# A change to a kernel

A Trainium2 kernel in Tile. Each change is traced through the code before it is run; then its result is given, and at the end why.

## The inputs

From the reference program:

~~~python
D_MODEL = 1024
BATCH = 1
SEQ = 1024
DEPTH = 2
GRID_W = 64
CTX_LEN = 256
N_MIXERS = 2
N_A = (DEPTH + N_MIXERS - 1) // N_MIXERS
N_B = DEPTH // N_MIXERS
LAST_CTX_READER = (DEPTH - 1) - ((DEPTH - 1) % N_MIXERS)
ALPHA = (2 * DEPTH) ** 0.25
BETA = (8 * DEPTH) ** -0.25
GLA_HEADS = 4
GLA_DK = D_MODEL // 2
GLA_DV = D_MODEL
GLA_DK_HEAD = GLA_DK // GLA_HEADS
GLA_DV_HEAD = GLA_DV // GLA_HEADS
GLA_RANK = 16
GLA_GATE_NORM = 16.0
GLA_CHUNK = GRID_W
GLA_Q_SCALE = GLA_DK_HEAD ** -0.5
GLA_CTX_COLS = GLA_DK + GLA_DV + 2 * GLA_RANK
GLA_IN = GLA_CTX_COLS + GLA_DK + GLA_DV
GM_WIDTH = 3 * D_MODEL
GM_GROUPS = 4
GM_CHUNK = 128
GM_ROWS_PER_CHUNK = GM_CHUNK // GRID_W
FFN_HIDDEN = -(-8 * D_MODEL // (3 * 256)) * 256
kernel_name = 'hybrid_gla_gmlp_prefix_dit'
_drawn_inputs = setup_inputs
def setup_inputs(seed: int = 0) -> dict:
    key = jax.random.key(seed)
    ks = jax.random.split(key, 24)
    D = D_MODEL
    def nrm(k, shape, s):
        return jax.random.normal(k, shape, jnp.float32) * s
    return {
        'x': nrm(ks[0], (BATCH, SEQ, D), 1.0),
        'c': nrm(ks[1], (BATCH, D), 1.0),
        'ctx': nrm(ks[2], (BATCH, CTX_LEN, D), 1.0),
        'c_ctx': nrm(ks[3], (D,), 1.0),
        'mod_w': nrm(ks[4], (DEPTH, D, 6 * D), 0.5 * D ** -0.5),
        'mod_b': nrm(ks[5], (DEPTH, 6 * D), 0.02),
        'ln_g': 1.0 + nrm(ks[6], (DEPTH, 2, D), 0.02),
        'ln_b': nrm(ks[7], (DEPTH, 2, D), 0.02),
        'gla_w_in': nrm(ks[8], (N_A, D, GLA_IN), D ** -0.5),
        'gla_w_decay': nrm(ks[9], (N_A, 2, GLA_RANK, GLA_DK), GLA_RANK ** -0.5),
        'gla_b_decay': 1.0 + nrm(ks[10], (N_A, 2, GLA_DK), 0.1),
        'gla_norm_g': 1.0 + nrm(ks[11], (N_A, GLA_DV_HEAD), 0.02),
        'gla_w_out': nrm(ks[12], (N_A, GLA_DV, D), BETA * GLA_DV ** -0.5),
        'gm_w_in': nrm(ks[13], (N_B, D, 2 * GM_WIDTH), D ** -0.5),
        'gm_ln_g': 1.0 + nrm(ks[14], (N_B, GM_WIDTH), 0.02),
        'gm_ln_b': nrm(ks[15], (N_B, GM_WIDTH), 0.02),
        'gm_w_s': nrm(ks[16], (N_B, GM_GROUPS, GM_CHUNK, GM_CHUNK), GM_CHUNK ** -0.5),
        'gm_b_s': 1.0 + nrm(ks[17], (N_B, GM_CHUNK, GM_GROUPS), 0.02),
        'gm_w_out': nrm(ks[18], (N_B, GM_WIDTH, D), BETA * GM_WIDTH ** -0.5),
        'ffn_w_gate': nrm(ks[19], (DEPTH, D, FFN_HIDDEN), D ** -0.5),
        'ffn_w_up': nrm(ks[20], (DEPTH, D, FFN_HIDDEN), D ** -0.5),
        'ffn_w_down': nrm(ks[21], (DEPTH, FFN_HIDDEN, D), BETA * FFN_HIDDEN ** -0.5),
    }
def setup_inputs(seed=0):
    import zlib
    import numpy as np
    out = dict(_drawn_inputs(seed))
    spreads = {}
    factors = {'ctx': 6.738,
     'c_ctx': 8.0,
     'mod_b': 4.215,
     'gla_w_decay': 4.64,
     'gla_b_decay': 8.0,
     'gla_norm_g': 39.487,
     'gm_ln_g': 47.88,
     'gm_ln_b': 50.073,
     'gm_b_s': 51.106}
    for name, (base, spread) in spreads.items():
        noise = np.random.default_rng([zlib.crc32(name.encode()), seed]).standard_normal(out[name].shape)
        drawn = base * np.exp(spread * noise) if base else spread * noise
        out[name] = __import__('jax').numpy.asarray(drawn.astype(out[name].dtype))
    for name, factor in factors.items():
        out[name] = (out[name] * factor).astype(out[name].dtype)
    return out
~~~

## The kernel

This version passes the check below. Parts that the changes do not touch are left out, as marked.

~~~python
import math
from contextlib import ExitStack
import concourse.bass as bass
import concourse.tile as tile
from concourse import mybir
from concourse._compat import with_exitstack
F32 = mybir.dt.float32
F32R = mybir.dt.float32r
U32 = mybir.dt.uint32
NOSYNC = mybir.DependencyInfo(mybir.DependencyClass.NoSync, mybir.DependencyReason.DATA)
AF = mybir.ActivationFunctionType
ALU = mybir.AluOpType
P = 128
D = 1024
NF = D // P
T = 1024
NT = T // P
LC = 256
NH = 4
DKH = 128
DVH = 256
RANK = 16
GATE_NORM = 16.0
CTX_COLS = 512 + 1024 + 32
HID = 2816
NHID = HID // P
GMW = 3072
NGM = GMW // P
GMG = 4
DEPTH = 2
ALPHA = (2 * DEPTH) ** 0.25
Q_SCALE = DKH ** -0.5
LN_EPS = 1e-5
RMS_EPS = 1e-6
NPOOL = 2
MID = 4
FB = 4
BG = 2
EARLY = 4
OGB = [[0, 1], [2, 3, 4], [5, 6, 7]]
# ... lines 41 to 50 left out
):
    nc = tc.nc
    V = nc.vector
    S = nc.scalar
    G = nc.gpsimd
    PSUM = bass.MemoryType.PSUM
    DRAM = bass.MemoryType.DRAM
    cp = ctx.enter_context(tc.tile_pool(name="cp", bufs=1))
    rp = ctx.enter_context(tc.tile_pool(name="rp", bufs=4))
    wp = ctx.enter_context(tc.tile_pool(name="wp", bufs=8))
    zp = ctx.enter_context(tc.tile_pool(name="zp", bufs=33))
    sp = ctx.enter_context(tc.tile_pool(name="sp", bufs=8))
    kp = ctx.enter_context(tc.tile_pool(name="kp", bufs=6))
    tpool = ctx.enter_context(tc.tile_pool(name="tp", bufs=10))
    pm = ctx.enter_context(tc.tile_pool(name="pm", bufs=4, space=PSUM))
    pa = ctx.enter_context(tc.tile_pool(name="pa", bufs=4, space=PSUM))
    dr = ctx.enter_context(tc.tile_pool(name="dr", bufs=1, space=DRAM))
    cnt = [0]
    def nm(s):
        cnt[0] += 1
        return f"{s}_{cnt[0]}"
    def R(shape=(P, D), dt=F32):
        return rp.tile(list(shape), dt, tag="r", name=nm("raw"))
    def W(shape, dt=F32R):
        return wp.tile(list(shape), dt, tag="w", name=nm("w"))
    def Z(shape=(P, D), dt=F32, name="z"):
        return zp.tile(list(shape), dt, tag="z", name=nm(name))
    def SS(shape=(P, 512), dt=F32, name="s"):
        return sp.tile(list(shape), dt, tag="s", name=nm(name))
    def KK(shape=(P, P), dt=F32, name="k"):
        return kp.tile(list(shape), dt, tag="k", name=nm(name))
    def TT(n=8, name="t"):
        return tpool.tile([P, n], F32, tag="t", name=nm(name))
    def PM(shape=(P, 512)):
        return pm.tile(list(shape), F32, tag="pm", name=nm("pm"))
    def PA(shape=(P, 512)):
        return pa.tile(list(shape), F32, tag="pa", name=nm("pa"))
    def f32(ap):
        return ap.bitcast(F32)
    def sub_lo(lo, src, hi):
        V.tensor_tensor(out=lo, in0=src, in1=f32(hi), op=ALU.subtract)
    def mm3(ps, lhs, rhs, first, last):
        nc.tensor.matmul(ps, lhsT=lhs[0], rhs=rhs[0], start=first, stop=False)
        nc.tensor.matmul(ps, lhsT=lhs[0], rhs=rhs[1], start=False, stop=False)
        nc.tensor.matmul(ps, lhsT=lhs[1], rhs=rhs[0], start=False, stop=last)
    def mmf(ps, lhsT, rhs, first=True, last=True):
        nc.tensor.matmul(ps, lhsT=lhsT, rhs=rhs, start=first, stop=last)
    cst_t = cp.tile([P, 3 * P], F32, name="cst_t")
    nc.sync.dma_start(cst_t, cst)
    ident = cst_t[:, 0:P]
    diag2 = cst_t[:, P:2 * P]
    ones = cst_t[:, 2 * P:3 * P]
    msk_t = cp.tile([P, P], U32, name="msk_t")
# ... lines 104 to 114 left out
    cols0 = cp.tile([P, 34], F32, name="cols0")
    cols1 = cp.tile([P, 80], F32, name="cols1")
    ps = PA()
    nc.tensor.transpose(ps[:, 0:34], vec0[0:34, :], ident[0:34, 0:34])
    S.activation(cols0[:, 0:16].rearrange("p (f w) -> p f w", w=2),
                 ps[:, 0:16].rearrange("p (w f) -> p f w", w=2), AF.Silu)
    V.tensor_copy(cols0[:, 16:34], ps[:, 16:34])
    ps = PA()
    nc.tensor.transpose(ps[:, 0:80], vec1[0:80, :], ident[0:80, 0:80])
    V.tensor_copy(cols1, ps[:, 0:80])
    norm_col = cols0[:, 16:18]
    def ada_acc(i, n):
# ... lines 127 to 129 left out
        for kt in range(NF):
# ... lines 131 to 133 left out
            if kt == 0:
                V.tensor_scalar(acc, raw, sc, None, op0=ALU.mult)
                V.tensor_tensor(out=acc[0:1, :], in0=acc[0:1, :], in1=brow[0:1, :], op=ALU.add)
            else:
                V.scalar_tensor_tensor(acc, raw, sc, acc, op0=ALU.mult, op1=ALU.add)
            if kt < NF - 1:
                yield
        return acc
    box = {}
    pending = []
    def background(steps):
        for _ in range(steps):
            if not pending:
                return
            try:
                next(pending[0])
            except StopIteration:
                pending.pop(0)
    def ada_col(acc, dst):
        ps = PA()
        for f in range(NF):
            mmf(ps[:, f:f + 1], acc[:, f * P:(f + 1) * P], ones[:, 0:1])
        V.tensor_copy(dst, ps[:, 0:NF])
    def ada_row(key, i, n):
        acc = yield from ada_acc(i, n)
        d = dr.tile([1, D], F32, name="row_" + key)
        for hh in range(2):
            sl = slice(hh * 512, (hh + 1) * 512)
            ps = PA()
            mmf(ps, ones, acc[:, sl])
            row = SS(name="grow")
            S.copy(row[0:1, :], ps[0:1, :])
            nc.sync.dma_start(d[:, sl], row[0:1, :])
        box[key] = d[0, :]
        yield
    def col_tile(name):
        return cp.tile([P, NF], F32, name=name)
    def next_cols(key, i, s, li, n_sh, n_sc):
        Sc, Bc = col_tile("S" + key), col_tile("B" + key)
        ada_col((yield from ada_acc(li, n_sh)), Bc)
        yield
        ada_col((yield from ada_acc(li, n_sc)), Sc)
        V.tensor_scalar(Sc, Sc, 1.0, None, op0=ALU.add)
        t = TT(name="lb")
        o = 48 + (i * 2 + s) * 8
        V.tensor_tensor(out=t[:, 0:NF], in0=cols1[:, o:o + 8], in1=Sc, op=ALU.mult)
        V.tensor_tensor(out=Bc, in0=Bc, in1=t[:, 0:NF], op=ALU.add)
        V.tensor_scalar(Sc, Sc, 1.0 / ALPHA, None, op0=ALU.mult)
        box[key] = (Sc, Bc)
        yield
    S0 = [col_tile("S0a"), col_tile("S0c")]
    B0 = [col_tile("B0a"), col_tile("B0c")]
    for n in range(2):
        rows, sums = PM(), Z((P, 2, 512), name="ada")
        for kt in range(NF):
            raw = R()
            nc.sync.dma_start(raw, mod_w[0, kt * P:(kt + 1) * P, n * D:(n + 1) * D])
            mmf(rows[0:2, :], cols0[:, 2 * kt:2 * kt + 2], raw[:, 0:512], kt == 0, kt == NF - 1)
            for cond in range(2):
                sc = cols0[:, 2 * kt + cond:2 * kt + cond + 1]
                if kt == 0:
                    V.tensor_scalar(sums[:, cond, :], raw[:, 512:1024], sc, None, op0=ALU.mult)
                else:
                    V.scalar_tensor_tensor(sums[:, cond, :], raw[:, 512:1024], sc, sums[:, cond, :],
                                           op0=ALU.mult, op1=ALU.add)
        mrow = SS(name="mrow")
        S.copy(mrow[0:2, :], rows[0:2, :])
        ps = PA((P, NF, 2))
        for f in range(4):
            nc.tensor.transpose(ps[:, f, :], mrow[0:2, f * P:(f + 1) * P], ident[0:2, 0:2])
            for cond in range(2):
                mmf(ps[:, 4 + f, cond:cond + 1], sums[:, cond, f * P:(f + 1) * P], ones[:, 0:1])
        for cond in range(2):
            V.tensor_tensor(out=(B0, S0)[n][cond], in0=ps[:, :, cond], in1=cols0[:, 18 + n * 8:26 + n * 8], op=ALU.add)
            if n == 1:
                V.tensor_scalar(S0[cond], S0[cond], 1.0, None, op0=ALU.add)
    def new_a(half):
        return [[Z((P, 2, 512), F32R, "a") for _ in range(4)] for _ in range(2)]
    def make_a(src, Sc, Bc, dst, n):
        w = n * P
        for f in range(NF):
            ps = PA((P, w))
            for t in range(n):
                nc.tensor.transpose(ps[:, t * P:(t + 1) * P], src[t][:, f * P:(f + 1) * P], ident)
            av = SS((P, w), name="av")
            S.activation(av, ps, AF.Identity, scale=Sc[:, f:f + 1], bias=Bc[:, f:f + 1])
            hi, lo = dst(f)
            V.tensor_copy(hi, av)
            sub_lo(lo, av, hi)
    A = [None, None]
    def a_dst(half):
        return lambda f: (A[half][0][f // 2][:, f % 2, :], A[half][1][f // 2][:, f % 2, :])
    def a_rhs(kt, half):
        return [A[half][p][kt // 2][:, kt % 2, :] for p in range(2)]
    def a_lhs(kt, t):
        o = (t % 4) * P
        return [A[t // 4][p][kt // 2][:, kt % 2, o:o + P] for p in range(2)]
    def a_dst2(tp):
        half, o = tp // 2, (tp % 2) * 256
        return lambda f: tuple(A[half][p][f // 2][:, f % 2, o:o + 256] for p in range(2))
    def load2(src, tp):
        ts = []
        for t in range(2):
            xt = Z(name="xt")
            nc.sync.dma_start(xt, src[0, (tp * 2 + t) * P:(tp * 2 + t + 1) * P, :])
            ts.append(xt)
        return ts
    def make_x(tp):
        if tp % 2 == 0:
            A[tp // 2] = new_a(tp // 2)
        make_a(load2(x, tp), S0[0], B0[0], a_dst2(tp), 2)
    AC = [[None] * 2 for _ in range(2)]
    def make_ctx():
        for p in range(2):
            for g in range(2):
                AC[p][g] = Z((P, 4, LC), F32R, "ac")
        make_a(load2(ctx_in, 0), S0[1], B0[1], lambda f: (AC[0][f // 4][:, f % 4, :], AC[1][f // 4][:, f % 4, :]), 2)
    def ac_rhs(kt):
        return [AC[p][kt // 4][:, kt % 4, :] for p in range(2)]
    def ac_lhs(kt, t):
        return [AC[p][kt // 4][:, kt % 4, t * P:(t + 1) * P] for p in range(2)]
    def w_col(w, c0):
        raw = R((P, NF, P))
        nc.sync.dma_start(raw, w[:, c0:c0 + P].rearrange("(k p) c -> p k c", p=P))
        hi, lo = W((P, NF, P)), W((P, NF, P))
        S.copy(hi, raw)
        sub_lo(lo, raw, hi)
        return hi, lo
    def w_blk(w, c0):
        his, los = [], []
        for g in range(2):
            raw = R((P, 4, 256))
            nc.sync.dma_start(
                raw, w[g * 512:(g + 1) * 512, c0:c0 + 256].rearrange("(k p) c -> p k c", p=P))
            hi, lo = W((P, 4, 256)), W((P, 4, 256))
            S.copy(hi, raw)
            sub_lo(lo, raw, hi)
            his.append(hi)
            los.append(lo)
        return lambda kt: [his[kt // 4][:, kt % 4, :], los[kt // 4][:, kt % 4, :]]
    def w_down(w, j, grow, after=None, early=False):
        raw = Z(name="wraw") if early else R()
        load = nc.sync.dma_start(raw, w[j * P:(j + 1) * P, :])
        if early:
            queue_after(load, after)
        G.tensor_tensor(out=raw, in0=raw, in1=grow, op=ALU.mult)
        hi, lo = Z(dt=F32R, name="wd"), Z(dt=F32R, name="wd") if early else W((P, D))
        queue_after(S.copy(hi, raw), after)
        sub_lo(lo, raw, hi)
        return hi, lo
    def queue_after(ins, after):
        if after is not None:
            tc.add_manual_dep(ins.ins, after.ins.name, NOSYNC, reason="slot order")
        return ins
    def proj_col(ps, w, rhs):
        for kt in range(NF):
            mm3(ps, [w[0][:, kt, :], w[1][:, kt, :]], rhs(kt), kt == 0, kt == NF - 1)
    def proj_tok(ps, wb, lhs):
        for kt in range(NF):
            mm3(ps, lhs(kt), wb(kt), kt == 0, kt == NF - 1)
    w_in = gla_w_in[0]
    v_d = dr.tile([T, D], F32, name="v_d")
    r_d = dr.tile([T, D], F32, name="r_d")
    pending += [next_cols("SB1", 0, 0, 0, 3, 4), ada_row("g1", 0, 2), ada_row("g2", 0, 5)]
    later = [next_cols("SB2", 0, 1, 1, 0, 1), ada_row("g3", 1, 2), next_cols("SB3", 1, 0, 1, 3, 4), ada_row("g4", 1, 5)]
    pending += later[:EARLY]
    for rb in range(NH):
        wb = w_blk(w_in, CTX_COLS + 512 + rb * 256)
        for tpair in range(NT // 2):
            if rb == 0:
                make_x(tpair)
            ps = PM((P, 2, 256))
            for q in range(2):
                proj_tok(ps[:, q, :], wb, lambda kt: a_lhs(kt, tpair * 2 + q))
            rt = SS((P, 2, 256), name="rt")
            silu_i = S.activation(rt, ps, AF.Silu)
# ... lines 310 to 314 left out
    def load_set(name, after):
        pre = S.preload_act_table_set(name)
        tc.add_manual_dep(pre.ins, after.ins.name, NOSYNC, reason="table set")
        return pre
    def after_set(ins, pre):
        tc.add_manual_dep(ins.ins, pre.ins.name, NOSYNC, reason="table set")
        return ins
    expln = load_set("natural_log_exp_and_others", silu_i)
    raw = R((P, NF, 32))
    nc.sync.dma_start(raw, w_in[:, 1536:1568].rearrange("(k p) c -> p k c", p=P))
    wa = [W((P, NF, 4, 32)), W((P, NF, 4, 32))]
    for g in range(4):
        S.copy(wa[0][:, :, g, :], raw)
        sub_lo(wa[1][:, :, g, :], raw, wa[0][:, :, g, :])
    AS = Z((P, T), F32R, "AS")
    ASC = cp.tile([P, LC], F32R, name="ASC")
    def stack(dst, ps, n):
        S.copy(dst[0:96, :], ps[0:96, :])
        V.tensor_tensor(out=dst[64:96, :], in0=ps[64:96, :], in1=f32(dst[64:96, :]), op=ALU.subtract)
        V.tensor_copy(dst[96:128, :], one_rows[96:128, 0:n])
# ... lines 335 to 337 left out
    for half in range(2):
        ps = PM()
        proj_col(ps, wa_v, lambda kt: a_rhs(kt, half))
        stack(AS[:, half * 512:(half + 1) * 512], ps, 512)
    WS = Z((P, 2, 512), F32R, "WS")
    wraw = R((P, 2, 512))
    V.memset(wraw, 0.0)
    for d in range(2):
# ... lines 346 to 348 left out
        for r0 in (96, 97):
            nc.sync.dma_start(wraw[r0:r0 + 1, d, :], gla_b_decay[0, d:d + 1, :])
    S.copy(WS, wraw)
    wlo = W((P, 2, 512))
    sub_lo(wlo, wraw, WS)
    V.tensor_copy(WS[32:64], f32(wlo[32:64]))
    V.tensor_scalar(wraw[96:128], f32(wlo[96:128]), ident[96:128, 97:98], None, op0=ALU.mult)
    V.scalar_tensor_tensor(WS[96:128], f32(WS[96:128]), ident[96:128, 96:97], wraw[96:128],
                           op0=ALU.mult, op1=ALU.add)
    raw = R()
    nc.sync.dma_start(raw, tri)
    TR = Z((P, D), F32R, "TR")
    V.tensor_copy(TR, raw)
    TF = TR[:, 0:512]
    TFK = TR[:, 382:512]
    TBB = TR[:, 640:1024]
    TBK = TR[:, 512:642]
    KQ = {}
    def qk_proj(c0, scale, key, half, ctile=None):
        tiles = KQ.setdefault(key, [None] * 4)
        for q in range(2):
            tiles[half * 2 + q] = Z((P, NH, 256), name=key)
        for h in range(NH):
            w = w_col(w_in, c0 + h * P)
            ps = PM()
            proj_col(ps, w, lambda kt: a_rhs(kt, half))
            for q in range(2):
                dst = tiles[half * 2 + q][:, h, :]
                src = ps[:, q * 256:(q + 1) * 256]
                if q:
                    S.activation(dst, src, AF.Copy, scale=scale)
                else:
                    V.tensor_scalar(dst, src, scale, None, op0=ALU.mult)
            if ctile is not None:
                ps = PM((P, LC))
                proj_col(ps, w, ac_rhs)
                S.copy(ctile[:, h, :], ps)
            yield
    def v_proj(half, with_ctx):
        for vb in range(NH):
            wb = w_blk(w_in, 512 + vb * 256)
            for tpair in range(half * 2, half * 2 + 2):
                ps = PM((P, 2, 256))
                for q in range(2):
                    proj_tok(ps[:, q, :], wb, lambda kt: a_lhs(kt, tpair * 2 + q))
                vt = SS((P, 2, 256), name="vt")
                S.copy(vt, ps)
                nc.sync.dma_start(
                    v_d[tpair * 256:(tpair + 1) * 256, vb * 256:(vb + 1) * 256].rearrange(
                        "(q p) c -> p q c", p=P), vt)
                yield
            if with_ctx:
                ps = PM((P, 2, 256))
                for q in range(2):
                    proj_tok(ps[:, q, :], wb, lambda kt: ac_lhs(kt, q))
                S.copy(VC[vb // 2][:, vb % 2], ps)
                yield
    def kq(key, t, h0, h1):
        o = (t % 2) * P
        return KQ[key][t // 2][:, h0:h1, o:o + P]
    kc = Z((P, NH, LC), name="kc")
    VC = [Z((P, 2, 2, 256), name="vc") for _ in range(2)]
    for _ in qk_proj(0, 1.0, "k", 1, kc):
        background(BG)
    ps = PM((P, LC))
    proj_col(ps, wa_v, ac_rhs)
    stack(ASC, ps, LC)
    for _ in v_proj(1, True):
        background(BG)
    def gates(d, stk, o):
        ps = PM()
        mmf(ps, stk[:, o:o + P], WS[:, d, :])
        u = SS(name="u")
        S.activation(u, ps, AF.Abs)
        after_set(S.activation(u, u, AF.Exp, scale=-1.0), expln)
        S.activation(u, u, AF.Ln, bias=1.0)
        V.scalar_tensor_tensor(u, ps, 0.0, u, op0=ALU.min, op1=ALU.subtract)
        g = Z((P, 2, 512), F32R, "g")
        S.copy(g[:, 0, :], u)
        sub_lo(g[:, 1, :], u, g[:, 0, :])
        return g
    def cums(ps, g, h, tmat):
        nc.tensor.matmul(ps, lhsT=g[:, 0, h * P:(h + 1) * P], rhs=tmat, start=True, stop=False)
        nc.tensor.matmul(ps, lhsT=g[:, 1, h * P:(h + 1) * P], rhs=tmat, start=False, stop=True)
    def kst_update(d, g, kview, vview, s_old, s_new):
        tmat, e0, dl = ((TFK, 2, 1), (TBK, 0, 128))[d]
        for hp in range(2):
            ps = PA((P, 2, 130))
            for q in range(2):
                cums(ps[:, q, :], g, hp * 2 + q, tmat)
            ek = Z((P, 1024))
            E = ek[:, 0:260].rearrange("p (q c) -> p q c", q=2)
            after_set(S.activation(E, ps, AF.Exp), expln)
            ks = ek[:, 260:516].rearrange("p (q c) -> p q c", q=2)
            V.tensor_tensor(out=ks, in0=kview(hp * 2, hp * 2 + 2), in1=E[:, :, e0:e0 + P], op=ALU.mult)
            pt = PA((P, 2, P))
            for q in range(2):
                nc.tensor.transpose(pt[:, q, :], ks[:, q, :], ident)
            kt_ = ek[:, 516:772].rearrange("p (q c) -> p q c", q=2)
            S.copy(kt_, pt)
            po = PA((P, 2, 256))
            for q in range(2):
                mmf(po[:, q, :], kt_[:, q, :], vview(hp * 2 + q))
            if s_old is None:
                V.tensor_copy(s_new[:, hp * 2:hp * 2 + 2, :], po)
            else:
                for q in range(2):
                    h = hp * 2 + q
                    V.scalar_tensor_tensor(s_new[:, h, :], s_old[:, h, :], E[:, q, dl:dl + 1],
                                           po[:, q, :], op0=ALU.mult, op1=ALU.add)
            yield
    S_ctx = [None, None]
    Sb = [None] * NT
    gb = {}
    def state():
        return Z((P, NH, 256), name="S")
    def context_chain():
        for d in (1, 0):
            st = None
            for ti in ((0, 1), (1, 0))[d]:
                g = gates(d, ASC, ti * P)
                new = state()
                yield from kst_update(
                    d, g, lambda h0, h1: kc[:, h0:h1, ti * P:(ti + 1) * P],
                    lambda h: VC[h // 2][:, h % 2, ti, :], st, new)
                st = new
            S_ctx[d] = st
        Sb[NT - 1] = S_ctx[1]
        gb[NT - 1] = gates(1, AS, (NT - 1) * P)
    def backward(ts):
        for t in ts:
            vt = Z(name="vt")
            nc.sync.dma_start(vt, v_d[t * P:(t + 1) * P, :])
            if t > 1:
                gb[t - 1] = gates(1, AS, (t - 1) * P)
            Sb[t - 1] = state()
            yield from kst_update(1, gb.pop(t), lambda h0, h1: kq("k", t, h0, h1),
                                  lambda h: vt[:, h * 256:(h + 1) * 256], Sb[t], Sb[t - 1])
    def interleave(chain, work):
        chain, work = chain_of(chain), chain_of(work)
        while True:
            a = next(chain, chain)
            b = next(work, chain)
            background(BG)
            if a is chain and b is chain:
                break
    def chain_of(gens):
        for g in gens:
            yield from g
    interleave([context_chain(), backward(range(NT - 1, 3, -1))],
               [qk_proj(CTX_COLS, Q_SCALE, "q", 1), qk_proj(0, 1.0, "k", 0), v_proj(0, False)])
    interleave([backward(range(3, 0, -1))], [qk_proj(CTX_COLS, Q_SCALE, "q", 0)])
    background(99)
    def rstd(ss, n, scale, eps, sqrt=False):
        v = TT(name="var")[:, 0:n]
        V.tensor_scalar(v, ss, scale, eps, op0=ALU.mult, op1=ALU.add)
        y = TT(name="y")[:, 0:n]
        if sqrt:
            S.activation(y, v, AF.Sqrt)
            V.reciprocal(y, y)
        else:
            S.activation(y, v, AF.Ln)
            S.activation(y, y, AF.Exp, scale=-0.5)
        w = TT(name="nw")[:, 0:n]
        V.tensor_tensor(out=w, in0=y, in1=y, op=ALU.mult)
        V.tensor_tensor(out=w, in0=w, in1=v, op=ALU.mult)
        V.tensor_scalar(w, w, -0.5, 1.5, op0=ALU.mult, op1=ALU.add)
        V.tensor_tensor(out=y, in0=y, in1=w, op=ALU.mult)
        return y
    OG = [Z(name="ogt") for _ in range(NT)]
    NS = NT * NH
    St = {0: S_ctx[0]}
    tok, heads = {}, {}
    def stage0(t):
        tk = tok[t] = {"g": [gates(0, AS, t * P), gates(1, AS, t * P)]}
        tk["v"] = R()
        nc.sync.dma_start(tk["v"], v_d[t * P:(t + 1) * P, :])
        tk["r"] = R()
        nc.sync.dma_start(tk["r"], r_d[t * P:(t + 1) * P, :])
    def stage1(n):
        t, h = divmod(n, NH)
        g = tok[t]["g"]
        pf = PM()
        cums(pf, g[0], h, TF)
        pb = PM((P, 384))
        cums(pb, g[1], h, TBB)
        E = W((P, 8, P), F32)
        S.activation(E[:, 0:4, :], pf.rearrange("p (a c) -> p a c", c=P), AF.Exp)
        S.activation(E[:, 4:7, :], pb.rearrange("p (a c) -> p a c", c=P), AF.Exp)
        qh = kq("q", t, h, h + 1)
        kh = kq("k", t, h, h + 1)
        Q = W((P, 8, P), F32)
        box["F"] = V.tensor_tensor(out=Q[:, 0:4:2, :], in0=E[:, 0:4:2, :], in1=qh.to_broadcast([P, 2, P]), op=ALU.mult)
        V.tensor_tensor(out=Q[:, 1:4:2, :], in0=E[:, 1:4:2, :], in1=kh.to_broadcast([P, 2, P]), op=ALU.mult)
        V.tensor_tensor(out=Q[:, 4:6, :], in0=E[:, 4:6, :], in1=qh.to_broadcast([P, 2, P]), op=ALU.mult)
        V.tensor_tensor(out=Q[:, 6:7, :], in0=E[:, 6:7, :], in1=kh, op=ALU.mult)
        heads[n] = {"E": E, "Q": Q}
    def stage2(n):
        hd = heads[n]
        Q = hd["Q"]
        px = PA((P, 3, P))
        mmf(px[:, 0, :], Q[:, 1, :], Q[:, 0, :])
        mmf(px[:, 1, :], Q[:, 6, :], Q[:, 5, :])
        nc.tensor.transpose(px[:, 2, :], Q[:, 3, :], ident)
        X = hd["X"] = KK(name="X")
        V.tensor_tensor(out=X, in0=px[:, 0, :], in1=diag2, op=ALU.mult)
        V.copy_predicated(X, msk_t, px[:, 1, :])
        kT = hd["kT"] = KK(name="kT")
        S.copy(kT, px[:, 2, :])
    def stage3(n):
        t, h = divmod(n, NH)
        hd, tk = heads.pop(n), tok[t]
        if h == 0:
            tk["ssq"] = TT(name="ssq")
            if t < NT - 1:
                St[t + 1] = Z((P, NH, 256), name="S")
        if h % 2 == 0:
            tk["po"] = PA((P, 2, 256))
        vt, po = tk["v"], tk["po"]
        vh = vt[:, h * 256:(h + 1) * 256]
        oh = po[:, h % 2, :]
        mmf(oh, hd["Q"][:, 2, :], St[t][:, h, :], True, False)
        mmf(oh, hd["Q"][:, 4, :], Sb[t][:, h, :], False, False)
        mmf(oh, hd["X"], vh, False, True)
        if t < NT - 1:
            pst = PA((P, 256))
            mmf(pst, hd["kT"], vh)
            V.scalar_tensor_tensor(St[t + 1][:, h, :], St[t][:, h, :], hd["E"][:, 2, P - 1:P], pst,
                                   op0=ALU.mult, op1=ALU.add)
        junk = SS((P, 256), name="junk")
        S.activation(junk, oh, AF.Square, accum_out=tk["ssq"][:, h:h + 1])
        if h % 2 == 1:
            y = rstd(tk["ssq"][:, h - 1:h + 1], 2, 1.0 / DVH, RMS_EPS)
            for q in range(2):
                hh = h - 1 + q
                V.scalar_tensor_tensor(OG[t][:, hh * 256:(hh + 1) * 256], po[:, q, :], y[:, q:q + 1],
                                       tk["r"][:, hh * 256:(hh + 1) * 256], op0=ALU.mult, op1=ALU.mult)
    def row_tile(src, scale, after=None):
        row = Z(name="row")
        if scale == 1.0:
            queue_after(nc.sync.dma_start(row, src.partition_broadcast(P)), after)
            return row
        raw = R()
        nc.sync.dma_start(raw, src.partition_broadcast(P))
        queue_after(S.activation(row, raw, AF.Copy, scale=scale), after)
        return row
    def og_weights(fs):
        return [w_down(gla_w_out[0], f, box["g1t"], None, fs[0] == 0) for f in fs]
    stage0(0)
    for n in range(NS + 2):
        if n == NS - FB:
            box["g1t"] = row_tile(box["g1"], 1.0)
            box["wd0"] = og_weights(OGB[0])
        if n % NH == 0 and n // NH + 1 < NT:
            stage0(n // NH + 1)
        if n < NS:
            stage1(n)
# ... lines 606 to 609 left out
    def down_tok(t, lhs, wds):
        res = []
        for ch in range(2):
            ps = PA()
            n = len(wds)
            for j in range(n):
                mm3(ps, lhs(j, t), [w[:, ch * 512:(ch + 1) * 512] for w in wds[j]], j == 0, j == n - 1)
            res.append(ps)
        return res
    def add_acc(acc, pss):
        for ch in range(2):
            sl = slice(ch * 512, (ch + 1) * 512)
            V.tensor_tensor(out=acc[:, sl], in0=acc[:, sl], in1=pss[ch], op=ALU.add)
    def stats_tok(acc):
        st = kp.tile([P, 2, 6], F32, tag="st", name=nm("st"))
        for ch in range(2):
            V.bn_stats(out=st[:, ch, :], in_=acc[:, ch * 512:(ch + 1) * 512])
        mv = TT(name="mv")
        V.bn_aggr(out=mv[:, 0:2], in_=st)
        return mv[:, 0:1], rstd(mv[:, 1:2], 1, 1.0, LN_EPS, True)
    TI = {"T2": (0, 0), "T1": (0, 1), "T3": (1, 0), "T4": (1, 1)}
    TB = [None, None]
    def make_t(src, Sc, Bc, half):
# ... lines 633 to 636 left out
        for f in range(4):
            bs = []
            for g in range(2):
                ff = g * 4 + f
                ps = PA()
                for t in range(4):
                    nc.tensor.transpose(ps[:, t * P:(t + 1) * P], src[t][:, ff * P:(ff + 1) * P], ident)
                bv = SS(name="bv")
                S.activation(bv, ps, AF.Identity, scale=Sc[:, ff:ff + 1], bias=Bc[:, ff:ff + 1])
# ... lines 646 to 652 left out
            def split(dst, v, e):
                S.copy(dst[0], v)
                e.tensor_tensor(out=dst[1], in0=v, in1=f32(dst[0]), op=ALU.subtract)
            fo = f % 2
# ... lines 657 to 660 left out
    def t_op(i, kt, half, p):
        b11, b2, tt = TB[half]
        if i == "B11":
            return b11[p][:, kt, :]
        if i in ("B21", "B22"):
            o = 0 if i == "B21" else 256
            return b2[p][kt // 2][:, kt % 2, o:o + 256]
        m, w = TI[i]
        return tt[p][m][kt // 2][:, w, kt % 2, :]
    PROD = [("A11", "B11", 0), ("S2", "T2", 1), ("S1", "T1", 2), ("A12", "B21", 0),
            ("S3", "T3", 1), ("S4", "B22", 2), ("A22", "T4", 1)]
    def w_ops(blk, split):
        a11, a12, a21, a22, s3 = blk
        sub, add = ALU.subtract, ALU.add
        yield split(a11)
        G.tensor_tensor(out=s3, in0=a11, in1=a21, op=sub)
        V.tensor_tensor(out=a21, in0=a21, in1=a22, op=add)
        V.tensor_tensor(out=a11, in0=a21, in1=a11, op=sub)
        yield split(a11)
        yield split(a21)
        yield split(a12)
        G.tensor_tensor(out=a12, in0=a12, in1=a11, op=sub)
        yield split(s3)
        yield split(a12)
        yield split(a22)
    def run_units(units):
        ops = list(units[0][0]())
        yield
        for n, (_, product, accs, hs, use) in enumerate(units):
            nxt = units[n + 1][0]() if n + 1 < len(units) else None
            xs = accs()
            x1, x2, x3 = xs
            r, new, spare = {}, [], []
            def piece(k, like):
                if hs is None or len(hs) == 2:
                    r[k] = [SS(name=k) for _ in like]
                else:
                    if not spare:
                        t = SS(name=k)
                        spare.extend([t[:, 256:512], t[:, 0:256]])
                    r[k] = [spare.pop()]
                return zip(r[k], like)
            for m, (_, i, x) in enumerate(PROD):
                product(xs[x], ops[m], i, m < 3)
                if m == 0:
                    for d, q in piece("p1", x1):
                        box["p1"] = S.copy(d, cut(q, hs))
                elif m == 1 or m == 4:
                    for (d, q), p in zip(piece("u2" if m == 1 else "u3", x2), r["p1"]):
                        V.tensor_tensor(out=d, in0=p, in1=cut(q, hs), op=ALU.add)
                elif m == 2:
                    for d, q in piece("e", x3):
                        S.copy(d, cut(q, hs))
                if nxt is not None:
                    new.append(next(nxt))
            ops = new
            use(xs, r)
            yield
    def cut(t, hs):
        if hs is None or len(hs) == 2:
            return t
        return t[:, hs[0] * 256:hs[0] * 256 + 256]
    def unit_col(w, c0, hs, use):
        def operands():
            raws = []
            for g in range(2):
                raw = R((P, 4, 256))
                nc.sync.dma_start(
                    raw, w[g * 512:(g + 1) * 512, c0:c0 + 256].rearrange("(k p) c -> p k c", p=P))
                raws.append(raw)
            s3 = SS((P, 4, P), name="s3")
            return w_ops((raws[0][:, :, 0:P], raws[1][:, :, 0:P], raws[0][:, :, P:256], raws[1][:, :, P:256], s3),
                         split)
        def split(src):
            op = W((P, 2, 4, P))
            S.copy(op[:, 0], src)
            sub_lo(op[:, 1], src, op[:, 0])
            return op
        def product(ps, op, i, first):
            for h in hs:
                o = ps[0][:, h * 256:(h + 1) * 256]
                for kt in range(4):
                    for n, (a, b) in enumerate(((0, 0), (0, 1), (1, 0))):
                        nc.tensor.matmul(o, lhsT=op[:, a, kt, :], rhs=t_op(i, kt, h, b),
                                         start=first and h == hs[0] and kt == 0 and n == 0, stop=kt == 3 and n == 2,
                                         skip_group_check=True)
        return operands, product, lambda: ([PM()], [PM()], [PA()]), hs, use
    def halves(t, hs, w):
        return t.rearrange("p (h w t) -> p h w t", h=len(hs), w=2)[:, :, w, :]
    def h3(t, hs):
        return cut(t, hs).rearrange("p (h t) -> p h t", t=256)
    def r3(t):
        return t.rearrange("p (h t) -> p h t", t=256)
    def act_blocks(func, ga, gb, xs, r, hs):
        S.activation(halves(ga, hs, 0), h3(xs[0][0], hs), func)
        V.tensor_tensor(out=halves(gb, hs, 0), in0=r3(r["p1"][0]), in1=h3(xs[1][0], hs), op=ALU.add)
        last = G.tensor_tensor(out=halves(gb, hs, 1), in0=r3(r["u3"][0]), in1=r3(r["e"][0]), op=ALU.add)
        V.tensor_tensor(out=halves(ga, hs, 1), in0=r3(r["u2"][0]), in1=h3(xs[2][0], hs), op=ALU.add)
        S.activation(halves(ga, hs, 1), halves(ga, hs, 1), func)
        S.activation(gb, gb, func)
        return last
    def mul_blocks(ga, gb, xs, r, hs):
        def mul(e, dst, in1):
            e.tensor_tensor(out=dst, in0=dst, in1=in1, op=ALU.mult)
        mul(V, halves(ga, hs, 0), h3(xs[0][0], hs))
        for k, x, g, w in (("p1", 1, gb, 0), ("u2", 2, ga, 1)):
            t = r[k][0]
            V.tensor_tensor(out=t, in0=t, in1=cut(xs[x][0], hs), op=ALU.add)
            mul(V, halves(g, hs, w), r3(t))
        t = r["u3"][0]
        G.tensor_tensor(out=t, in0=t, in1=r["e"][0], op=ALU.add)
        mul(G, halves(gb, hs, 1), r3(t))
    def store_rows(dst, c0, ga, gb, hs):
        sl = slice(hs[0] * 512, (hs[-1] + 1) * 512)
        nc.sync.dma_start(dst[c0:c0 + P, sl], ga)
        nc.sync.dma_start(dst[c0 + P:c0 + 2 * P, sl], gb)
    def unit_order(n):
        return [(0, [0]), (0, [1])] + [(u, [0, 1]) for u in range(1, n)]
    acc = [None] * NT
    def finish_next(i, s, key, xn_d, after):
        grow = row_tile(ln_g[i, s], ALPHA, after)
        def norm(a, t):
            mean, y = stats_tok(a)
            if t % 4 < NPOOL:
                my = TT(name="my")[:, 0:1]
                V.scalar_tensor_tensor(my, mean, -1.0, y, op0=ALU.mult, op1=ALU.mult)
                S.activation(a, a, AF.Identity, scale=y, bias=my)
                G.tensor_tensor(out=a, in0=a, in1=grow, op=ALU.mult)
            else:
                V.scalar_tensor_tensor(a, a, mean, grow, op0=ALU.subtract, op1=ALU.mult)
                S.activation(a, a, AF.Copy, scale=y)
        def finish(half):
            ts = range(half * 4, half * 4 + 4)
            make_t([acc[t] for t in ts], *box[key], half)
            for t in ts:
                nc.sync.dma_start(xn_d[t * P:(t + 1) * P, :], acc[t])
        return norm, finish
    def finish_out(after):
        grow, brow = row_tile(ln_g[1, 1], 1.0, after), row_tile(ln_b[1, 1], 1.0, after)
        def norm(a, t):
            mean, y = stats_tok(a)
            V.scalar_tensor_tensor(a, a, mean, grow, op0=ALU.subtract, op1=ALU.mult)
            V.scalar_tensor_tensor(a, a, y, brow, op0=ALU.mult, op1=ALU.add)
            nc.sync.dma_start(out[0, t * P:(t + 1) * P, :], a)
        return norm, lambda half: None
    def last_block(run, js, finish, units):
        run(js, range(4), True)
        run(js, range(4, MID), True)
        finish(0)
        next(units, None)
        run(js, range(MID, 8), True)
        next(units, None)
        finish(1)
        for _ in units:
            pass
    def residual(i, s, xn_d):
        def start(after):
            for t in range(NT):
                acc[t] = Z(name="acc")
                queue_after(nc.sync.dma_start(acc[t], xn_d[t * P:(t + 1) * P, :]), after)
            brow = row_tile(ln_b[i, s], ALPHA, after)
            return lambda t: G.tensor_tensor(out=acc[t], in0=acc[t], in1=brow, op=ALU.add)
        return start
    def out_product(n, hidden, w_out, gate, fin, after, start, units):
        grow = row_tile(gate, 1.0, after)
        hT, wds = {}, {}
        def prep(js):
            for j in js:
                wds[j] = w_down(w_out, j, grow, after=after)
                hT[j] = hidden(j, after)
        def run(js, ts, last=False):
            lhs = lambda jj, t: [hT[js[jj]][p][:, t * P:(t + 1) * P] for p in range(2)]
            for t in ts:
                add_acc(acc[t], down_tok(t, lhs, [wds[j] for j in js]))
                if last:
                    norm(acc[t], t)
        sizes = [3] * (n // 3) if n % 3 == 0 else [3] * (n // 3 - 2) + [2, 2, 3] if n % 3 == 1 else None
        blocks = [list(range(sum(sizes[:b]), sum(sizes[:b + 1]))) for b in range(len(sizes))]
        prep(blocks[0])
        offset = start(after)
        norm, finish = fin(after)
        for b in range(len(blocks) - 1):
            prep(blocks[b + 1])
            run(blocks[b], range(NT))
            if b < 2:
                for t in range(b * 4, b * 4 + 4):
                    offset(t)
        last_block(run, blocks[-1], finish, units)
    def loaded(src):
        def hidden(j, after):
            raw = R()
            nc.sync.dma_start(raw, src[j * P:(j + 1) * P, :])
            hi, lo = [Z((P, T), F32R, "hT") for _ in range(2)]
            queue_after(S.copy(hi, raw), after)
            sub_lo(lo, raw, hi)
            return hi, lo
        return hidden
# ... lines 858 to 871 left out
    xn1 = dr.tile([T, D], F32, name="xn1")
    norm, finish = finish_next(0, 0, "SB1", xn1, box["F"])
    def og_run(ops, ts, last=False):
        lhs, wds, first = ops
        for t in ts:
# ... lines 877 to 888 left out
    def og_ops(fs):
        wds = box["wd0"] if fs[0] == 0 else og_weights(fs)
        return og_lhs(fs), wds, fs[0] == 0
    def ffn_units(i, h_d, steps):
        tiles = {}
        def gate(u, hs):
            def use(xs, r):
                if len(hs) == 1:
                    tiles[u] = [SS(name="gate"), SS(name="gate")]
                else:
                    tiles[u] = [Z(name="gate"), Z(name="gate")]
                box["last"] = act_blocks(AF.Silu, *tiles[u], xs, r, hs)
            return unit_col(ffn_w_gate[i], u * 256, hs, use)
        def up(u, hs):
            def use(xs, r):
                mul_blocks(*tiles[u], xs, r, hs)
                store_rows(h_d, u * 256, *tiles[u], hs)
                background(steps)
            return unit_col(ffn_w_up[i], u * 256, hs, use)
        return run_units([k(u, hs) for u, hs in unit_order(HID // 256) for k in (gate, up)])
    def ffn_down(i, h_d, key, ln, xn_d, fin, units):
        out_product(NHID, loaded(h_d), ffn_w_down[i], box[key], fin, box["last"],
                    residual(*ln, xn_d), units)
    h0_d = dr.tile([HID, T], F32, name="h0_d")
    h1_d = dr.tile([HID, T], F32, name="h1_d")
    xn2 = dr.tile([T, D], F32, name="xn2")
    xn3 = dr.tile([T, D], F32, name="xn3")
# ... lines 916 to 924 left out
    gv_d = dr.tile([T, GMW], F32, name="gv_d")
    gu_d = dr.tile([GMW, T], F32, name="gu_d")
    NVB = GMW // 512
    gst = cp.tile([P, NT, NVB, 6], F32, name="gst")
    def unit_tok(w, c0, vb, hs):
        def load(g, o):
            raw = R((P, 4, 256))
            nc.sync.dma_start(raw, w[g * 512:(g + 1) * 512, c0 + o:c0 + o + 256].rearrange("(k p) c -> p k c", p=P))
            return raw
        def operands():
            return w_ops((load(0, 0), load(1, 0), load(0, 256), load(1, 256), Z((P, 4, 256), name="s3")), split)
        def split(src):
            hi, lo = W((P, 4, 256)), W((P, 4, 256))
            S.copy(hi, src)
            sub_lo(lo, src, hi)
            return hi, lo
        def product(ps, op, i, first):
            for hi_, h in enumerate(hs):
                for q in range(2):
                    o = ps[hi_][:, q * 256:(q + 1) * 256]
                    for kt in range(4):
                        for n, (a, b) in enumerate(((0, 0), (0, 1), (1, 0))):
                            nc.tensor.matmul(o, lhsT=t_op(i, kt, h, b)[:, q * P:(q + 1) * P], rhs=op[a][:, kt, :],
                                             start=first and q == 0 and kt == 0 and n == 0, stop=kt == 3 and n == 2,
                                             skip_group_check=True)
        nh = len(hs)
        def accs():
            return [PM() for _ in range(nh)], [PM() for _ in range(nh)], [PA() for _ in range(nh)]
# ... lines 953 to 972 left out
    mv = cp.tile([P, NT, 2], F32, name="gmv")
    gr = cp.tile([P, 2, NT], F32, name="grs")
    bs_col = cp.tile([P, GMG], F32, name="bs_col")
# ... lines 976 to 978 left out
    def v_stats():
        for t in range(NT):
            V.bn_aggr(out=mv[:, t, :], in_=gst[:, t])
        V.tensor_copy(gr[:, 0, :], rstd(mv[:, :, 1], NT, 1.0, LN_EPS, True))
        V.scalar_tensor_tensor(gr[:, 1, :], mv[:, :, 0], -1.0, gr[:, 0, :], op0=ALU.mult, op1=ALU.mult)
# ... lines 984 to 986 left out
        ps = PA((P, 3, P))
# ... lines 988 to 997 left out
    def v_load(ct):
        vh = vhs[ct] = R((P, NT, P))
        nc.sync.dma_start(vh, gv_d[:, ct * P:(ct + 1) * P].rearrange("(t p) c -> p t c", p=P))
        for t in range(NT):
            S.activation(vh[:, t, :], vh[:, t, :], AF.Identity, scale=gr[:, 0, t:t + 1], bias=gr[:, 1, t:t + 1])
# ... lines 1003 to 1007 left out
        vh = vhs.pop(ct)
# ... lines 1009 to 1035 left out
    def gm_units():
        return run_units([unit_tok(gw_in, GMW + vb * 512, vb, hs)
                          for vb, hs in [(0, [0]), (0, [1])] + [(b, [0, 1]) for b in range(1, NVB)]]
                         + [unit_u(u) for u in range(GMW // 256)])
# ... lines 1040 to 1043 left out
_INS = ['x', 'c', 'ctx', 'c_ctx', 'mod_w', 'mod_b', 'ln_g', 'ln_b', 'gla_w_in', 'gla_w_decay',
        'gla_b_decay', 'gla_norm_g', 'gla_w_out', 'gm_w_in', 'gm_ln_g', 'gm_ln_b', 'gm_w_s', 'gm_b_s',
        'gm_w_out', 'ffn_w_gate', 'ffn_w_up', 'ffn_w_down']
_OUTS = [((1, T, D), 'float32')]
# ... lines 1048 to 1054 left out
    def f(a):
        return a.astype(np.float32) / np.float32(GATE_NORM)
# ... lines 1057 to 1063 left out
def kernel(**inputs):
# ... lines 1065 to 1073 left out
    for name, a in given.items():
        a = _np.ascontiguousarray(a)
        arrays[f"in_{name}_dram"] = a
        args.append(nc.dram_tensor(f"in_{name}_dram", a.shape, _mybir.dt.from_np(a.dtype), kind="ExternalInput").ap())
    for i, (shape, dtype) in enumerate(_OUTS):
        dt = _mybir.dt.from_np(_np.dtype(dtype))
        args.append(nc.dram_tensor(f"out_{i}_dram", shape, dt, kind="ExternalOutput").ap())
# ... lines 1081 to 1085 left out
~~~

## The check

Each version is built for the chip and then run in the instruction-level simulator with its race detector on. The run must end, and the outputs must be finite and agree with the reference within bounds. A version can fail by a data race, a semaphore race, a deadlock, NaN or inf, wrong values, a read of memory that it has not written, or a refusal by the build. The simulator fills memory that was never written with NaN and refuses most reads of bytes that still belong to an earlier tile. Tile gives a tile its slot at its first write; tiles of one tag take their slots in the order in which the code first writes them, while other ready work may be reordered; a deadlock over slots is found when the kernel is built.

## Change 1, to the kernel above

~~~diff
--- before.py
+++ after.py
@@ -430,74 +430,79 @@
     def cums(ps, g, h, tmat):
         nc.tensor.matmul(ps, lhsT=g[:, 0, h * P:(h + 1) * P], rhs=tmat, start=True, stop=False)
         nc.tensor.matmul(ps, lhsT=g[:, 1, h * P:(h + 1) * P], rhs=tmat, start=False, stop=True)
-    def kst_update(d, g, kview, vview, s_old, s_new):
-        tmat, e0, dl = ((TFK, 2, 1), (TBK, 0, 128))[d]
-        for hp in range(2):
-            ps = PA((P, 2, 130))
-            for q in range(2):
-                cums(ps[:, q, :], g, hp * 2 + q, tmat)
-            ek = Z((P, 1024))
-            E = ek[:, 0:260].rearrange("p (q c) -> p q c", q=2)
-            after_set(S.activation(E, ps, AF.Exp), expln)
-            ks = ek[:, 260:516].rearrange("p (q c) -> p q c", q=2)
-            V.tensor_tensor(out=ks, in0=kview(hp * 2, hp * 2 + 2), in1=E[:, :, e0:e0 + P], op=ALU.mult)
-            pt = PA((P, 2, P))
-            for q in range(2):
-                nc.tensor.transpose(pt[:, q, :], ks[:, q, :], ident)
-            kt_ = ek[:, 516:772].rearrange("p (q c) -> p q c", q=2)
-            S.copy(kt_, pt)
-            po = PA((P, 2, 256))
-            for q in range(2):
-                mmf(po[:, q, :], kt_[:, q, :], vview(hp * 2 + q))
-            if s_old is None:
-                V.tensor_copy(s_new[:, hp * 2:hp * 2 + 2, :], po)
-            else:
+    S_ctx = [None, None]
+    Sb = [None] * NT
+    def ctx_step(d, n):
+        ti = (n, 1 - n)[d]
+        def put(new):
+            S_ctx[d] = new
+            if d == 1:
+                Sb[NT - 1] = new
+        return dict(d=d, stk=ASC, o=ti * P, old=lambda: S_ctx[d], put=put,
+                    k=lambda h0, h1: kc[:, h0:h1, ti * P:(ti + 1) * P],
+                    v=lambda: lambda h: VC[h // 2][:, h % 2, ti, :])
+    def back_step(t):
+        def put(new):
+            Sb[t - 1] = new
+        def load():
+            vt = Z(name="vt")
+            nc.sync.dma_start(vt, v_d[t * P:(t + 1) * P, :])
+            return lambda h: vt[:, h * 256:(h + 1) * 256]
+        return dict(d=1, stk=AS, o=t * P, old=lambda: Sb[t], put=put, v=load,
+                    k=lambda h0, h1: kq("k", t, h0, h1))
+    def chain(steps):
+        def decay(s):
+            s["g"] = gates(s["d"], s["stk"], s["o"])
+        def keys(s):
+            tmat, s["e0"], s["dl"] = ((TFK, 2, 1), (TBK, 0, 128))[s["d"]]
+            E = s["E"] = Z((P, 4, 256), name="E")
+            for hp in range(2):
+                ps = PA((P, 2, 130))
+                for q in range(2):
+                    cums(ps[:, q, :], s["g"], hp * 2 + q, tmat)
+                hs = slice(hp * 2, hp * 2 + 2)
+                after_set(S.activation(E[:, hs, 0:130], ps, AF.Exp), expln)
+                ks = E[:, hs, s["e0"]:s["e0"] + P]
+                V.tensor_tensor(out=ks, in0=s["k"](hp * 2, hp * 2 + 2), in1=ks, op=ALU.mult)
+        def turn(s):
+            s["vh"] = s["v"]()
+            for hp in range(2):
+                ks = s["E"][:, hp * 2:hp * 2 + 2, s["e0"]:s["e0"] + P]
+                pt = PA((P, 2, P))
+                for q in range(2):
+                    nc.tensor.transpose(pt[:, q, :], ks[:, q, :], ident)
+                S.copy(ks, pt)
+        def state(s):
+            old, new, E = s["old"](), Z((P, NH, 256), name="S"), s["E"]
+            for hp in range(2):
+                po = PA((P, 2, 256))
+                for q in range(2):
+                    mmf(po[:, q, :], E[:, hp * 2 + q, s["e0"]:s["e0"] + P], s["vh"](hp * 2 + q))
+                if old is None:
+                    V.tensor_copy(new[:, hp * 2:hp * 2 + 2, :], po)
+                    continue
                 for q in range(2):
                     h = hp * 2 + q
-                    V.scalar_tensor_tensor(s_new[:, h, :], s_old[:, h, :], E[:, q, dl:dl + 1],
+                    V.scalar_tensor_tensor(new[:, h, :], old[:, h, :], E[:, h, s["dl"]:s["dl"] + 1],
                                            po[:, q, :], op0=ALU.mult, op1=ALU.add)
+            s["put"](new)
+        for i in range(len(steps) + 3):
+            for back, stage in ((3, state), (2, turn), (1, keys), (0, decay)):
+                if 0 <= i - back < len(steps):
+                    stage(steps[i - back])
             yield
-    S_ctx = [None, None]
-    Sb = [None] * NT
-    gb = {}
-    def state():
-        return Z((P, NH, 256), name="S")
-    def context_chain():
-        for d in (1, 0):
-            st = None
-            for ti in ((0, 1), (1, 0))[d]:
-                g = gates(d, ASC, ti * P)
-                new = state()
-                yield from kst_update(
-                    d, g, lambda h0, h1: kc[:, h0:h1, ti * P:(ti + 1) * P],
-                    lambda h: VC[h // 2][:, h % 2, ti, :], st, new)
-                st = new
-            S_ctx[d] = st
-        Sb[NT - 1] = S_ctx[1]
-        gb[NT - 1] = gates(1, AS, (NT - 1) * P)
-    def backward(ts):
-        for t in ts:
-            vt = Z(name="vt")
-            nc.sync.dma_start(vt, v_d[t * P:(t + 1) * P, :])
-            if t > 1:
-                gb[t - 1] = gates(1, AS, (t - 1) * P)
-            Sb[t - 1] = state()
-            yield from kst_update(1, gb.pop(t), lambda h0, h1: kq("k", t, h0, h1),
-                                  lambda h: vt[:, h * 256:(h + 1) * 256], Sb[t], Sb[t - 1])
-    def interleave(chain, work):
-        chain, work = chain_of(chain), chain_of(work)
-        while True:
-            a = next(chain, chain)
-            b = next(work, chain)
+    steps = ([ctx_step(1, 0), ctx_step(1, 1), ctx_step(0, 0), ctx_step(0, 1)]
+             + [back_step(t) for t in range(NT - 1, 0, -1)])
+    slots = chain(steps)
+    done, item = 0, 0
+    for work in (qk_proj(CTX_COLS, Q_SCALE, "q", 1), qk_proj(0, 1.0, "k", 0), v_proj(0, False),
+                 qk_proj(CTX_COLS, Q_SCALE, "q", 0)):
+        for _ in work:
+            item += 1
+            while done < (len(steps) + 3) * item // 20:
+                next(slots, None)
+                done += 1
             background(BG)
-            if a is chain and b is chain:
-                break
-    def chain_of(gens):
-        for g in gens:
-            yield from g
-    interleave([context_chain(), backward(range(NT - 1, 3, -1))],
-               [qk_proj(CTX_COLS, Q_SCALE, "q", 1), qk_proj(0, 1.0, "k", 0), v_proj(0, False)])
-    interleave([backward(range(3, 0, -1))], [qk_proj(CTX_COLS, Q_SCALE, "q", 0)])
     background(99)
     def rstd(ss, n, scale, eps, sqrt=False):
         v = TT(name="var")[:, 0:n]
~~~

### Trace

1. The diff, in order.
 - `kst_update` goes; four stages in `chain` replace it: `decay`, `keys`, `turn`, `state`.
 - One z tile `E`, (P,4,256) fp32, replaces the two `ek` tiles per step. It holds exp values, then scaled keys, then transposed keys. The PA shapes (2,130), (2,128) and (2,256) stay.
 - `context_chain` and `backward` become the step records `ctx_step` and `back_step`, with closures `old`, `put`, `k`, `v`. `gb`, the helper `state()`, `interleave` and `chain_of` go.
 - A counting driver spreads the trips of the chain over the work items. `background(99)` stays.

2. Does the driver run every trip? `steps` has 4 + 7 = 11 entries, so `range(len(steps) + 3)` gives 14 trips. The work yields 4 (q half 1), 4 (k half 0), 4·2 = 8 (`v_proj(0, False)`) and 4 (q half 0), 20 in all. At item 20, `14 * 20 // 20` is 14, so trips 0 to 13 all run. Trip numbers by item: item 2 runs trip 0, 3 runs 1, 5 runs 2, 6 runs 3, 8 runs 4, 9 runs 5, 10 runs 6, 12 runs 7, 13 runs 8, 15 runs 9, 16 runs 10, 18 runs 11, 19 runs 12, 20 runs 13. Nothing is dropped.

3. Recurrence by hand. `ti = (n, 1 - n)[d]` gives 1 then 0 for d=1, and 0 then 1 for d=0, the old order.
 - Trip 3: `state` of step 0, `old` is None, `tensor_copy`; `put` sets S_ctx[1] and Sb[7].
 - Trip 4: step 1 reads S_ctx[1] and replaces both names.
 - Trip 5: step 2 finds S_ctx[0] None; trip 6 extends it.
 - Trip 7: step 4 (t=7) reads Sb[7], which is the context state, and writes Sb[6].
 - Trip 13: step 10 (t=1) reads Sb[1] and writes Sb[0].
 `old` is called at the state stage, after the previous trip's `put`. Each record is made in its own function call, so t and ti are bound per step. The recurrence is unchanged.

4. Are keys and values written before a step names them? `keys` for t=3 is step 8, trip 9, item 15; k half 0 finishes at item 8. For t=7 to 4 the half-1 keys exist before the loop. `turn` for t=3 is trip 10, item 16. It loads `v_d[384:512]`, all 1024 columns. `v_proj(0)` stores tpair 1 of vb 0, 1, 2 and 3 just before items 10, 12, 14 and 16. The store of vb=3 is coded before the `yield` that makes item 16, and the driver's body runs after it. So the load stands after all four stores by the margin of a single item, and Tile orders the DRAM tile's accesses. t=2 and t=1 load at items 18 and 19. Had trip 10 come at item 15, columns 768:1024 would have been unwritten; 14·15//20 = 10 runs only trip 9 there.

5. In-place reuse of `E`. The activation writes columns 0:130 of each head.
 - d=1: e0=0, so scaled keys occupy 0:128 and the decay is column 128.
 - d=0: e0=2, so keys occupy 2:130 and the decay is column 1.
 Does either rewrite strike the decay column? 128 lies outside 0:128 and 1 lies outside 2:130, so `E[:, h, s["dl"]:s["dl"] + 1]` still holds the exp value at the state stage. Columns 130:256 are neither written nor read.

6. The overlaps inside `E`. `V.tensor_tensor(out=ks, in0=..., in1=ks)` has identical in and out patterns; the Trainium skill warns of partial overlaps in the 2-port modes, and `tensor_tensor` has none, while the offset here is zero. `S.copy(ks, pt)` overwrites the transposes' source, but it needs both results in `pt`, so both reads are over, and Tile carries the WAR. Afterwards `E[:, h, e0:e0+P]` is token by channel and is lhsT against token by 256, giving channel by 256: the old product. Each operand is fp32 in SBUF, each destination PSUM; GpSimd is not involved.

7. PSUM. Within `ps` the q=0 cumulative pair ends before the q=1 start. The Trainium skill says a `first_mm` clears bits over the bank and not data, so the finished q=0 sums survive. `pt` and `po` hold single matmuls only. Each PA tile is consumed by the next instruction of its own stage, so no PA tile is held across a trip and four slots cannot form a cycle. `gates` takes one PM tile and one SS tile within its call.

8. Slots of z, 33: does the deeper pipeline deadlock? Before item 1: A 16, AS/WS/TR 3, k half 1 2, kc 1, VC 2 = 24; AC is past its last reader. An accumulator in `ada_acc` is partly hidden; one z tile is allowed for it, as the background runs one generator and one accumulator at a time.
 - Items 1 to 4: 24 + 1 + q half 1 2 = 27; trips 0 and 1 add g0, E0, g1: 30.
 - Item 5: A[1]'s last reader is item 4, so 8 return before k half 0 takes 2.
 - Trip 10, item 16: A[0] 8 + 3 + k 4 + q 2 = 17; states 6 with Sb[3]; E of steps 7, 8, 9; vt of 7 and 8; g of 9 and 10; accumulator 1: 31 even with nothing released in the trip.
 - Trip 11, item 18: fixed 19 with q half 0; states 6; E8, E9, vt8, g10, accumulator: 30. Sb[2] makes 31. `state` needs no further tile and frees E8 and vt8; vt9 and E10 then bring it back to 31.
 - Trip 13: 19 + 9 states + E10 + vt10 + 1 = 31.
 Every release depends on tiles coded earlier, so no first write waits on a later one. After the loop A[0] goes before OG's eight arrive, and the live states are the same nine as before.

9. The sync queue: could a `vt` load block loads behind it? By step 8 its slot is available without any later DMA. The R and W rings see no new user, since `chain` calls neither.

10. Removed names. In the printed code `gb` appears elsewhere only as a parameter of `act_blocks`, `mul_blocks` and `store_rows`. `interleave`, `chain_of` and the old `state` have no other printed use; lines 606-609 and 916-924 are left out and are not guessed at. `steps` elsewhere is a parameter. `S` remains the engine; `s` is the record.

11. Background work. The driver calls `background(BG)` 20 times against some two dozen before, so some ada steps shift. Roughly 80 steps are queued in total, of which, by the printed calls, 64 run earlier plus in this loop or thereabouts, and `background(99)` covers any that are left before `box["g1"]` and the column pairs are read. The activation sets are held by `after_set(..., expln)` on both Exp calls, as `expln` precedes them.

12. Forecast: no fault was found. The riskiest new access is the load of `v_d` for t=3 in `turn`; it is closed by `while done < (len(steps) + 3) * item // 20`, which reaches trip 10 only at item 16, after the last store of tpair 1. Next is the overwriting of `E`, closed by the columns of step 5. What remains is the chance of a slot count upset by the hidden accumulator. The version is expected to pass.

Verdict before the run: it passes the check (chance of passing: 88 in 100).

### Result

The version passed the check.

## Why change 1 passed

A near version produced NaN or inf:

~~~text
NonfiniteError: v_d_230 has 32768 nan elements, 25%
~~~

From that version to this one:

~~~diff
--- before.py
+++ after.py
@@ -465,6 +465,6 @@
                 ks = E[:, hs, s["e0"]:s["e0"] + P]
                 V.tensor_tensor(out=ks, in0=s["k"](hp * 2, hp * 2 + 2), in1=ks, op=ALU.mult)
+        def turn(s):
             s["vh"] = s["v"]()
-        def turn(s):
             for hp in range(2):
                 ks = s["E"][:, hp * 2:hp * 2 + 2, s["e0"]:s["e0"] + P]
~~~

The easiest place to break is the `v_d` reload for t=3. `back_step(3)` is `steps` index 8, so its `turn` is trip 10 (`i - back` = 8 with back 2). `while done < (len(steps) + 3) * item // 20` with 14 trips reaches trip 10 at item 16, since 14·16//20 = 11. Item 16 is the last yield of `v_proj(0, False)`, and its store of columns 768:1024 for rows 256:512 is coded before that yield. So `s["vh"] = s["v"]()` under `def turn(s)` reads only written rows.

The near version has that line at the end of `keys`, one trip earlier: trip 9, item 15 (14·15//20 = 10). By then vb=3 has stored only tpair 0. Rows 384:512 lack 128·256 = 32768 of 131072 elements, exactly the message's 25% in `v_d_230`. There t=2 loads at item 16, which is already safe, so t=3 is the only early load.

The deciding rule is the order of the code: a dependency can bind a load only to stores traced before it. The message gives the simulator's response, NaN for DRAM never written. In `E`, the decay column (128 or 1) lies outside the rewritten key columns, 0:128 or 2:130.

On a chip. No chip run of this version is shown, and a pass in the simulator leaves that open.

The trace in hindsight. The forecast was right. Step 4 decided it: it placed the load at item 16, gave the one-item margin, and named columns 768:1024 as unwritten at item 15, which the near run confirms. Step 11's "64 run earlier plus in this loop or thereabouts" is an estimate from the printed calls: the printed `background(BG)` calls are 4 + 12 + 20 = 36, at two steps each, so 72 steps, of which, if these calls are taken alone, five only pop a finished generator and 67 are yields out of 80; calls in the left-out lines add to that, and `background(99)` covers any that are left. Step 8 allowed one z tile for the accumulator in the partly left-out `ada_acc`, a guess; the pass settles that the build found no slot deadlock. Step 10 left lines 606 to 609 and 916 to 924 open; the pass shows no missing name stopped the run there.

To carry over. When a pipelined rewrite moves a DRAM reload between stages, compute from the driver's formula the work item at which each reload is traced, and check that every store covering its rows and columns is coded before that item.
